# A change to a kernel

A Trainium2 kernel in Tile for eight cores. Each change is traced through the code before it is run; then its result is given, and at the end why.

## The inputs

From the reference program:

~~~python
D_MODEL = 1024
BATCH = 1
SEQ = 1024
DEPTH = 1
CHUNK = 64
EPS = 1e-6
DN_HEADS = 4
DN_DK = 128
DN_DV = 128
DN_QK_W = DN_HEADS * DN_DK
DN_V_W = DN_HEADS * DN_DV
DN_QKV_W = 2 * DN_QK_W + DN_V_W
CONV_WIDTH = 4
SWA_Q_HEADS = 8
SWA_KV_HEADS = 2
SWA_HEAD_DIM = 64
SWA_Q_W = SWA_Q_HEADS * SWA_HEAD_DIM
SWA_KV_W = SWA_KV_HEADS * SWA_HEAD_DIM
SWA_WINDOW = 128
SWA_WINDOW_CHUNKS = SWA_WINDOW // CHUNK
PEER_HEADS = 8
PEER_N_KEYS = 128
PEER_N_EXPERTS = PEER_N_KEYS * PEER_N_KEYS
PEER_D_KEY = 256
PEER_D_HALF = PEER_D_KEY // 2
PEER_TOPK = 16
PEER_TOKEN_BLOCK = 128
IN_SIZES = (DN_QKV_W, DN_HEADS, DN_HEADS, DN_V_W, SWA_Q_W, SWA_KV_W, SWA_KV_W, D_MODEL, D_MODEL)
IN_WIDTH = sum(IN_SIZES)
kernel_name = 'hybrid_deltanet_swa_peer_block'
_drawn_inputs = setup_float32
def setup_float32(seed: int = 0) -> dict:
    key = jax.random.key(0)
    ks = jax.random.split(key, 24)
    f32 = jnp.float32
    L = DEPTH
    D = D_MODEL
    def nrm(k, shape, scale):
        return jax.random.normal(k, shape, f32) * scale
    dt = jnp.exp(jax.random.uniform(ks[8], (L, DN_HEADS), f32, math.log(1e-3), math.log(1e-1)))
    return {
        'x': nrm(ks[0], (BATCH, SEQ, D), 1.0),
        'c': nrm(ks[1], (BATCH, D), 1.0),
        'ada_w': nrm(ks[2], (L, D, 6 * D), 0.5 * D ** -0.5),
        'ada_b': nrm(ks[3], (L, 6 * D), 0.02),
        'norm1_gain': 1.0 + nrm(ks[4], (L, D), 0.02),
        'w_in': nrm(ks[5], (L, D, IN_WIDTH), D ** -0.5),
        'conv_w': nrm(ks[6], (L, DN_QKV_W, CONV_WIDTH), CONV_WIDTH ** -0.5),
        'dn_a_log': jnp.log(jax.random.uniform(ks[7], (L, DN_HEADS), f32, 1.0, 16.0)),
        'dn_dt_bias': dt + jnp.log(-jnp.expm1(-dt)),
        'dn_out_gain': 1.0 + nrm(ks[9], (L, DN_DV), 0.02),
        'swa_sinks': nrm(ks[10], (L, SWA_Q_HEADS), 1.0),
        'w_dn_up': nrm(ks[11], (L, DN_V_W, D), DN_V_W ** -0.5),
        'w_swa_up': nrm(ks[12], (L, SWA_Q_W, D), SWA_Q_W ** -0.5),
        'w_out': nrm(ks[13], (L, D, D), D ** -0.5),
        'norm2_gain': 1.0 + nrm(ks[14], (L, D), 0.02),
        'peer_w_q': nrm(ks[15], (L, D, PEER_HEADS * PEER_D_KEY), D ** -0.5),
        'peer_sub_keys': nrm(ks[16], (L, PEER_HEADS, 2, PEER_N_KEYS, PEER_D_HALF), PEER_D_HALF ** -0.5),
        'peer_u': nrm(ks[17], (L, PEER_N_EXPERTS, D), D ** -0.5),
        'peer_v': nrm(ks[18], (L, PEER_N_EXPERTS, D), PEER_HEADS ** -0.5),
        'final_gain': 1.0 + nrm(ks[19], (D,), 0.02),
    }
def setup_float32(seed=0):
    import zlib
    import numpy as np
    out = dict(_drawn_inputs(seed))
    spreads = {}
    factors = {'ada_b': 3.793,
     'norm1_gain': 8.0,
     'dn_out_gain': 8.0,
     'swa_sinks': 8.0,
     'norm2_gain': 51.134,
     'final_gain': 7.845}
    for name, (base, spread) in spreads.items():
        noise = np.random.default_rng([zlib.crc32(name.encode()), seed]).standard_normal(out[name].shape)
        drawn = base * np.exp(spread * noise) if base else spread * noise
        out[name] = __import__('jax').numpy.asarray(drawn.astype(out[name].dtype))
    for name, factor in factors.items():
        out[name] = (out[name] * factor).astype(out[name].dtype)
    return out
def setup_inputs():
    return {k: jnp.asarray(v).astype(jnp.bfloat16) for k, v in setup_float32(0).items()}
~~~

## The kernel

This version passes the check below. Parts that the changes do not touch are left out, as marked.

~~~python
from contextlib import ExitStack
import ml_dtypes
import numpy as np
import concourse.bass as bass
from concourse import mybir
F32, BF, F16 = mybir.dt.float32, mybir.dt.bfloat16, mybir.dt.float16
I32, U32, U16 = mybir.dt.int32, mybir.dt.uint32, mybir.dt.uint16
ACT = mybir.ActivationFunctionType
ALU = mybir.AluOpType
AX = mybir.AxisListType.X
GROUPS = [list(range(8))]
ALL8 = ("core_a", "core_b", "hbm")
EPS = 1e-6
def input_shard_spec():
    return {
        "ada_w": (None, None, ALL8),
        "ada_b": (None, ALL8),
        "peer_u": (None, ALL8, None),
        "peer_v": (None, ALL8, None),
    }
def _consts():
    p = np.arange(128)[:, None]
# ... lines 23 to 43 left out
def kernel(tc, ins, outs):
# ... lines 45 to 51 left out
    V = nc.vector
    G = nc.gpsimd
    with ExitStack() as top:
        cp = top.enter_context(tc.tile_pool(name="cp", bufs=1))
        psp = top.enter_context(tc.tile_pool(name="psp", bufs=8, space=bass.MemoryType.PSUM))
        def bank(shape, dt=F32):
            n = int(np.prod(shape[1:]))
            t = psp.tile([128, 2048 // mybir.dt.size(dt)], dt, tag="bank", name="bank")
            ap = t[:, 0:n]
            if len(shape) == 3:
                ap = ap.rearrange("p (a b) -> p a b", a=shape[1])
            return ap
        ar = top.enter_context(tc.tile_pool(name="ar", bufs=1))
        ARENA = 187
        def A(off, shape, dt, name):
            size = int(np.prod(shape[1:])) * mybir.dt.size(dt)
            assert off * 1024 + size <= ARENA * 1024, name
            return ar.tile(shape, dt, name=name, offset=int(off * 1024))
        def bump(start, end):
            cur = [start * 1024]
            def alloc(shape, dt, name):
                size = int(np.prod(shape[1:])) * mybir.dt.size(dt)
                o = cur[0]
                cur[0] += (size + 31) // 32 * 32
                assert cur[0] <= end * 1024, (name, cur[0] / 1024)
                return ar.tile(shape, dt, name=name, offset=o)
            return alloc
        act_copy = nc.scalar.copy
        dve_copy = V.tensor_copy
        ET = mybir.EngineType
        top.enter_context(tc.manual_schedule(engines={ET.PE, ET.DVE, ET.Activation, ET.SP}))
        a_idp, a_blob, a_fl = _consts()
        idp = cp.tile([128, 256], BF, name="idp")
        blob = cp.tile([128, 1664], BF, name="blob")
        vec = cp.tile([24, 128], BF, name="vec")
        vec2 = cp.tile([14, 128], BF, name="vec2")
        flg = cp.tile([128, 2], F32, name="flg")
# ... lines 89 to 99 left out
        QH = bump(80, 112)
# ... lines 101 to 104 left out
        def xload(i):
            nc.sync.dma_start(xh[:, 1 + 2 * i:3 + 2 * i, :], xin[bass.ds(half * 512 + 256 * i, 256), :].rearrange("(a p) d -> p a d", p=128))
        nc.sync.dma_start(idp[:], nc.inline_tensor(a_idp, "idp_t")[:, :])
        adw = ins["ada_w"][0].rearrange("(k p) c -> p k c", p=128)
        def adaload(i):
            nc.sync.dma_start(ada[:, 2 * i:2 * i + 2, :], adw[:, 2 * i:2 * i + 2, :])
# ... lines 111 to 120 left out
        def wqkv_load(ct, k0=0, k1=8):
            nc.sync.dma_start(wqkv[:, k0:k1, ct * 128:(ct + 1) * 128], win[:, k0:k1, bass.ds(ct * 512 + head * 128, 128)])
        mhalf = cp.tile([128, 8], F32, name="mhalf")
        G.memset(mhalf[:], -0.5)
        onesbf = cp.tile([128, 128], BF, name="onesbf")
        G.memset(onesbf[:], 1.0)
        epst = cp.tile([128, 2], F32, name="epst")
        G.memset(epst[:, 0:1], EPS)
        G.memset(epst[:, 1:2], -0.5 * float(np.log(128.0)))
        cw = cp.tile([128, 3, 4], BF, name="cw")
        adt = cp.tile([128, 8], BF, name="adt")
        snk = cp.tile([128, 8], BF, name="snk")
        gdn128 = cp.tile([128, 128], BF, name="gdn128")
        gate_t = cp.tile([128, 16], F16, name="gate_t")
        wqkv_load(1)
        def loads_before_mod():
            wqkv_load(0)
            nc.sync.dma_start(cw[:], ins["conv_w"][0].rearrange("(a r) j -> r a j", a=3)[bass.ds(head * 128, 128), :, :])
            nc.sync.dma_start(wab[:], win[:, :, 1536:1544])
            nc.sync.dma_start(flg[:], nc.inline_tensor(a_fl, "flg_t")[bass.ds(pid, 1), :, :].rearrange("o p f -> p (o f)"))
        def loads_after_mod():
            nc.sync.dma_start(adt[:, 0:4], ins["dn_a_log"][0, :].partition_broadcast(128))
            nc.sync.dma_start(adt[:, 4:8], ins["dn_dt_bias"][0, :].partition_broadcast(128))
            wqkv_load(2)
            nc.sync.dma_start(blob[:], nc.inline_tensor(a_blob, "blob_t")[:, :])
            nc.sync.dma_start(snk[:], ins["swa_sinks"][0, :].partition_broadcast(128))
            nc.sync.dma_start(gdn128[:], ins["dn_out_gain"][0, :].partition_broadcast(128))
        def w_cols(c0, n):
            return (8, n), win[:, :, c0:c0 + n]
# ... lines 150 to 164 left out
        W = {}
        def wload(*names):
            for name in names:
                off, ((a, b), src) = jobs[name]
                W[name] = A(off, [128, a, b], BF, name)
                nc.sync.dma_start(W[name][:], src)
        DL = bump(112, 151)
        xown = DL([128, 1024], BF, "xown")
        xoT = cp.tile([128, 8, 128], BF, name="xoT")
        ptb = [bank([128, 2, 512], F16) for _ in range(4)]
        pth = bank([128, 8, 64], F16)
        ssq = cp.tile([128, 5], F32, name="ssq")
        rs = cp.tile([128, 5], F32, name="rs")
# ... lines 178 to 181 left out
        def norm_stat(i):
            n = 64 if i == 0 else 128
            xi = xh[0:n, i, :]
            if i in (2, 4):
                V.scalar_tensor_tensor(junk2[:], xi, 1.0, xi, ALU.mult, ALU.mult, accum_out=ssq[:, i:i + 1])
            else:
                act(junk[0:n, :], xi, ACT.Square, accum_out=ssq[0:n, i:i + 1])
        def norm_rs(i, w=1):
            n, c = 64 if i == 0 else 128, slice(i, i + w)
            V.tensor_scalar(ssq[0:n, c], ssq[0:n, c], 1.0 / 1024, EPS, ALU.mult, ALU.add)
            G.tensor_tensor(rs[0:n, c], ssq[0:n, c], mhalf[0:n, 0:w], ALU.pow)
        def norm_scale(i, xn):
            n = 64 if i == 0 else 128
            V.tensor_scalar(xn[0:n, :], xh[0:n, i, :], rs[0:n, i:i + 1], None, ALU.mult)
        def norm_post(i, xn):
            for k in range(8):
                if i == 0:
                    nc.tensor.transpose(pth[:, k, :], xn[0:64, k * 128:(k + 1) * 128], id16[0:64, 0:64])
                else:
                    nc.tensor.transpose(ptb[k // 2][:, k % 2, (i - 1) * 128:i * 128], xn[:, k * 128:(k + 1) * 128], id16)
        vT = cp.tile([128, 38], F32, name="vT")
        sc = cp.tile([128, 8], F16, name="sc")
        pvec = bank([128, 38], BF)
        pwarm = bank([128, 512])
        def warm(n):
            for _ in range(n):
                mm(pwarm[:, 0:256], id_bf, idp[:], start=True, stop=True)
# ... lines 209 to 212 left out
        def mod_mm(k0, k1):
            for k in range(k0, k1):
                for i in range(6):
                    mm(pmod[:, i:i + 1], ada[:, k, i * 128:(i + 1) * 128], sc[:, k:k + 1], start=k == 0 and i == 0, stop=k == 7 and i == 5)
        mod_mm(0, 4)
        warm(14)
# ... lines 219 to 225 left out
        norm_rs(3, 2)
        dve_copy(vT[:], pvec)
        norm_post(1, xns[1])
        norm_post(2, xns[0])
# ... lines 230 to 232 left out
        modo = cp.tile([128, 6], F32, name="modo")
        V.tensor_tensor(modo[:], pmod, vT[:, 24:30], ALU.add)
        modr = cp.tile([128, 8, 6], F32, name="modr")
        def exchange(dst, src, pat, **kw):
            with tc.collective(replica_groups=GROUPS, shared_outs=[dst], sems=1) as cc:
                (recv,) = cc.sems
                inc = cc.remote_dma_broadcast_einops(dst, src, remote_sem=recv, **{kw["kind"]: pat})
                cc.wait_inc(recv, inc, acquire=[dst])
        def allgather(dst, src, pat):
            exchange(dst, src, pat, kind="repeat")
        def alltoall(dst, src, pat):
            exchange(dst, src, pat, kind="rearrange")
# ... lines 245 to 259 left out
        gs1 = cp.tile([128, 8], F32, name="gs1")
        V.scalar_tensor_tensor(gs1[:], mod[:, 8:16], 1.0, vT[:, 8:16], ALU.add, ALU.mult)
        for k in range(8):
            o, i = hT[:, k, 64:576], ptb[k // 2][:, k % 2, :]
            if k in (2, 3, 6):
                act(o, i, ACT.Identity, bias=mod[:, k:k + 1], scale=gs1[:, k:k + 1])
            else:
                V.tensor_scalar(o, i, gs1[:, k:k + 1], mod[:, k:k + 1], ALU.mult, ALU.add)
        norm_scale(0, xns[0])
        wload("sq", "skv")
        nc.sync.dma_start(xown[:], xin[bass.ds(pid * 128, 128), :])
        wload("g0", "g1", "z", "g2")
        htmp = A(44, [128, 8, 64], F32, "htmp")
        gs2 = cp.tile([128, 8], F32, name="gs2")
        def halo():
            norm_post(0, xns[0])
            V.tensor_tensor(htmp[:], pth, gs1[:].unsqueeze(2).to_broadcast([128, 8, 64]), ALU.mult)
            V.tensor_tensor(hT[:, :, 0:64], htmp[:], mod[:, 0:8].unsqueeze(2).to_broadcast([128, 8, 64]), ALU.add)
            V.scalar_tensor_tensor(gs2[:], mod[:, 32:40], 1.0, vT[:, 16:24], ALU.add, ALU.mult)
            G.tensor_copy(hO[:], hT[:, :, bass.ds(head * 128, 192)])
        OW = bump(151, 183)
# ... lines 281 to 288 left out
        MG = bump(154, 166)
# ... lines 290 to 296 left out
        UT = A(0, [128, 16, 8, 128], BF, "UT")
# ... lines 298 to 300 left out
        nmx = cp.tile([128, 8], F32, name="nmx")
        den = cp.tile([128, 8], F32, name="den")
        snf = cp.tile([128, 8], F32, name="snf")
        ngm = cp.tile([128, 8], F32, name="ngm")
        es = cp.tile([128, 8], F32, name="es")
        held, issued = [], [False]
        def freed(name):
            if issued[0]:
                wload(name)
            else:
                held.append(name)
        def gate(name, dst):
            w = W[name]
            p = bank([128, 512])
            for k in range(8):
                mm(p, hO[:, k, 64:192], w[:, k, :], start=k == 0, stop=k == 7)
                if k % 2 and k < 7:
                    yield
            act(dst, p, ACT.Tanh, scale=0.5)
            if name == "z":
                V.scalar_tensor_tensor(dst, dst, 1.0, p, ALU.add, ALU.mult)
                G.tensor_scalar(dst, dst, 0.5, None, ALU.mult)
                G.tensor_tensor(gz[:], dst.rearrange("p (a b) -> p a b", a=4), gdn128[:].unsqueeze(1).to_broadcast([128, 4, 128]), ALU.mult)
            else:
                G.tensor_scalar(dst, dst, 0.5, 0.5, ALU.mult, ALU.add)
            yield
        def fillers():
            w = W["sq"]
            psq = bank([128, 4, 128])
            for i in range(4):
                for k in range(8):
                    mm(psq[:, i, :], w[:, k, i * 128:(i + 1) * 128], hO[:, k, 64:192], start=k == 0, stop=k == 7)
                if i == 1:
                    yield
            act_copy(sqT[:], psq)
            wload("g3")
            yield
            w = W["skv"]
# ... lines 339 to 341 left out
            for kv in range(2):
                act_copy(skT[0:64, 0, kv, :], psk[kv * 64:kv * 64 + 64, :])
                dve_copy(skT[64:128, 1, kv, :], psk[kv * 64:kv * 64 + 64, :])
            yield
            psv = bank([128, 2, 128])
            for k in range(8):
                mm(psv[:, 0, :], hO[:, k, 0:128], w[:, k, 128:256], start=k == 0, stop=k == 7)
            for k in range(8):
                mm(psv[0:64, 1, :], hO[:, k, 128:192], w[:, k, 128:256], start=k == 0, stop=k == 7)
            act_copy(sv[:, 0, :], psv[:, 0, :])
            dve_copy(sv[0:64, 1, :], psv[0:64, 1, :])
            wload("wsu")
            yield
            yield from gate("g0", sgd[:, 0:512])
            yield from gate("g1", sgd[:, 512:1024])
            V.tensor_tensor(es[:], ngm[:], snf[:], ALU.subtract)
            act(es[:], es[:], ACT.Exp)
            V.tensor_tensor(den[:], den[:], es[:], ALU.add)
            V.reciprocal(den[:], den[:])
            for hb in range(2):
                pt0 = bank([128, 4, 128], F16)
                pt1 = bank([128, 4, 128], F16)
                for h in range(4):
                    nc.tensor.transpose(pt0[:, h, :], pr[:, hb * 4 + h, 0:128], id16)
                for h in range(4):
                    nc.tensor.transpose(pt1[0:64, h, :], pr[:, hb * 4 + h, 128:192], id16)
                act_copy(prT[:, hb * 4:hb * 4 + 4, 0, :], pt0)
                dve_copy(prT[0:64, hb * 4:hb * 4 + 4, 1, :], pt1[0:64])
                yield
            p = bank([128, 8, 128], BF)
            for k in range(8):
                nc.tensor.transpose(p[:, k, :], xown[:, k * 128:(k + 1) * 128], id_bf)
            dve_copy(xoT[:], p)
            yield
            pos = bank([128, 8, 64])
            for h in range(8):
                kv = slice((h // 4) * 64, (h // 4 + 1) * 64)
                mm(pos[:, h, :], prT[:, h, 0, :], sv[:, 0, kv], start=True, stop=False)
                mm(pos[:, h, :], prT[:, h, 1, :], sv[:, 1, kv], start=False, stop=True)
            V.tensor_tensor(osw[:], pos, den[:].unsqueeze(2).to_broadcast([128, 8, 64]), ALU.mult)
            yield
            yield from gate("g2", sgs[:, 0:512])
            pt = bank([128, 4, 128], F16)
            oswf = osw[:].rearrange("p a b -> p (a b)")
            for j in range(4):
                nc.tensor.transpose(pt[:, j, :], oswf[:, j * 128:(j + 1) * 128], id16)
            act_copy(oswT[:], pt)
            yield
        def s_fillers():
            for i in range(4):
                pb = bank([128, 2, 192])
                for j in range(2):
                    mm(pb[:, j, :], sqT[:, i, :], skT[:, j, i // 2, :], start=True, stop=False)
                    mm(pb[:, j, :], id_bf, smask[:], start=False, stop=True)
                V.tensor_reduce(nmx[:, 2 * i:2 * i + 2], pb, AX, ALU.max)
                V.scalar_tensor_tensor(ngm[:, 2 * i:2 * i + 2], nmx[:, 2 * i:2 * i + 2], -0.125, snf[:, 2 * i:2 * i + 2], ALU.mult, ALU.min)
                yield
                for j in range(2):
                    h = 2 * i + j
                    act(pr[:, h, :], pb[:, j, :], ACT.Exp, bias=ngm[:, h:h + 1], scale=0.125, accum_out=den[:, h:h + 1])
            yield
        def u_fillers():
            for i in range(4):
                un = W[f"u{i}"]
                for j in range(8):
                    p = bank([128, 4, 128], BF)
                    for k in range(4):
                        kk = (j % 2) * 4 + k
                        nc.tensor.transpose(p[:, k, :], un[:, j // 2, kk * 128:(kk + 1) * 128], id_bf)
                    UEVAC(UT[:, 4 * i + j // 2, (j % 2) * 4:(j % 2) * 4 + 4, :], p)
                    if j == 7 and i == 0:
                        freed("wq2")
                    yield
        nue = [0]
        def UEVAC(o, i):
            nue[0] += 1
            (act_copy if nue[0] % 3 == 0 or nue[0] > 10 else dve_copy)(o, i)
        def fill_sk():
            sk = W["sk"]
            ps = [bank([128, 8, 128], BF) for _ in range(2)]
            for n in range(2):
                for j in range(8):
                    nc.tensor.transpose(ps[n][:, j, :], sk[:, n * 8 + j, :], id_bf)
            def ev():
                for n in range(2):
                    dve_copy(sbT[:, n * 8:(n + 1) * 8, :], ps[n])
            return ev
        gens = {"f": fillers(), "u": u_fillers(), "s": s_fillers(), "z": gate("z", zth[:])}
        def fill(n=1, g="f"):
            for _ in range(n):
                next(gens[g], None)
        yT, pre, pcs = {}, {}, {}
        phalo = bank([128, 3, 4])
        nT = {}
        pps = {}
        def proj_mm(ct, n0=0, n1=8):
            if n0 == 0:
                pps[ct] = bank([128, 512])
            for n in range(n0, n1):
                k = (0, 2, 1, 3, 4, 5, 6, 7)[n]
                mm(pps[ct], wqkv[:, k, ct * 128:(ct + 1) * 128], hT[:, k, 64:576], start=n == 0, stop=n == 7)
        def proj_ev(ct):
            pre[ct] = QH([128, 516], F16, f"pre{ct}")
            dve_copy(pre[ct][:, 3:515], pps[ct])
        def proj_halo(cts):
            for ct in cts:
                for k in range(8):
                    mm(phalo[:, ct, 0:3], wqkv[:, k, ct * 128:(ct + 1) * 128], hT[:, k, 61:64], start=k == 0, stop=k == 7)
        def halo_ev(ct):
            V.tensor_scalar(pre[ct][:, 0:3], phalo[:, ct, 0:3], flg[:, 0:1], None, ALU.mult)
        def conv(ct):
            pc = bank([128, 512])
            for j in range(4):
                mm(pc, diag[:, ct * 4 + j, :], pre[ct][:, j:j + 512], start=j == 0, stop=j == 3)
            y = QH([128, 512], F16, f"yT{ct}")
            yT[ct] = y
            if ct == 2:
                vth = DL([128, 512], F32, "vth")
                act(vth[:], pc, ACT.Tanh, scale=0.5)
                V.scalar_tensor_tensor(y[:], vth[:], 1.0, pc, ALU.add, ALU.mult)
                return
            act(y[:], pc, ACT.Silu)
            if ct < 2:
                sq = QH([128, 512], BF, f"sq{ct}")
                V.tensor_tensor(sq[:], y[:], y[:], ALU.mult)
                pcs[ct] = sq
        lrs = {}
        def l2n_ln(ct):
            pq = bank([128, 512])
            mm(pq, onesbf[:], pcs[ct][:], start=True, stop=True)
            lrs[ct] = QH([128, 512], F32, f"lr{ct}")
            act(lrs[ct][:], pq, ACT.Ln, bias=epst[:, 0:1])
        def l2n_exp(ct):
            lr = lrs[ct]
            if ct == 0:
                act(lr[:], lr[:], ACT.Exp, scale=-0.5, bias=epst[:, 1:2])
            else:
                act(lr[:], lr[:], ACT.Exp, scale=-0.5)
            if ct == 1:
                l2n_mul(1)
        def l2n_mul(ct):
            n = DL([128, 512], F16, f"nT{ct}")
            V.tensor_tensor(n[:], yT[ct][:], lrs[ct][:], ALU.mult)
            nT[ct] = n
        proj_mm(1)
        proj_ev(1)
        halo()
        proj_mm(0)
        proj_ev(0)
        proj_halo((1, 0))
# ... lines 492 to 497 left out
        abs_ = cp.tile([128, 4, 8], F32, name="abs_")
        dve_copy(abs_[:], pab)
        av = cp.tile([128, 4], F32, name="av")
        bv = cp.tile([128, 4], F32, name="bv")
        hd = cp.tile([128, 2], F32, name="hd")
        dve_copy(av[:].unsqueeze(2), abs_[:, :, bass.ds(head, 1)])
        dve_copy(bv[:].unsqueeze(2), abs_[:, :, bass.ds(head + 4, 1)])
        dve_copy(hd[:, 0:1], adt[:, bass.ds(head, 1)])
        dve_copy(hd[:, 1:2], adt[:, bass.ds(head + 4, 1)])
        beta = cp.tile([128, 4], F32, name="beta")
        nbeta = cp.tile([128, 4], F32, name="nbeta")
# ... lines 509 to 511 left out
        sp1 = cp.tile([128, 4], F32, name="sp1")
        sp2 = cp.tile([128, 4], F32, name="sp2")
        ld = cp.tile([128, 4], F32, name="ld")
# ... lines 515 to 524 left out
        ea = cp.tile([128, 1], F32, name="ea")
# ... lines 526 to 537 left out
        gg = cp.tile([128, 16], F32, name="gg")
        V.tensor_scalar(gg[:, 0:4], pg[:, 0:4], -1.0, None, ALU.mult)
        V.tensor_tensor(gg[:, 4:8], pg[:, 4:8], gg[:, 0:4], ALU.add)
        eg = cp.tile([128, 12], F32, name="eg")
# ... lines 542 to 562 left out
        def bc4(m):
            return m.unsqueeze(1).to_broadcast([128, 4, 128])
        zbuf = {t: [DL([128, 4, 128], F16, f"{t}{i}") for i in range(2)] for t in ("z", "zt", "P")}
        zo, Pt, Wt, TT = (DL([128, 4, 128], F16, t) for t in ("zo", "Pt", "Wt", "TT"))
        z, P = zbuf["z"][0], zbuf["P"][0]
        V.tensor_tensor(z[:], tz[:], bc4(maskd), ALU.mult)
        G.tensor_tensor(zo[:], tz[:], bc4(masko), ALU.mult)
        l2n_ln(0)
        l2n_exp(0)
        act(eg[:, 0:8], pg, ACT.Exp)
        act(eg[:, 8:12], gg[:, 4:8], ACT.Exp)
        eG = DL([128, 512], F32, "eG")
        act(eG[:], pgb.rearrange("p a b -> p (a b)"), ACT.Exp)
        nc.scalar.preload_act_table_set("exp_and_others")
        kN = DL([128, 4, 128], F16, "kN")
        vN = DL([128, 4, 128], F16, "vN")
        EV = (act_copy, dve_copy)
        def transp2(src, t, h, ev=None):
            pt = bank([128, 2, 128], F16)
            for i in range(2):
                nc.tensor.transpose(pt[:, i, :], src[:, 2 * h + i, :], id16)
            (ev or EV[h])(t[:, 2 * h:2 * h + 2, :], pt)
        def mul2(pairs, t, h, ev=None):
            pt = bank([128, 2, 128])
            for i in range(2):
                c = 2 * h + i
                for n, (a, b) in enumerate(pairs):
                    mm(pt[:, i, :], a if a is id16 else a[:, c, :], b[:, c, :], start=n == 0, stop=n == len(pairs) - 1)
            (ev or EV[h])(t[:, 2 * h:2 * h + 2, :], pt)
        zt = zbuf["zt"][0]
        fill(2)
        for h in range(2):
            transp2(z, zt, h, dve_copy)
        V.tensor_tensor(P[:], z[:], bc4(id16), ALU.add)
        pkn = bank([128, 4, 128], F16)
        for c in range(4):
            nc.tensor.transpose(pkn[:, c, :], kT[:, c * 128:(c + 1) * 128], id16)
        aT = DL([128, 4, 128], F16, "aT")
        qdT = DL([128, 512], F16, "qdT")
        ke = DL([128, 4, 128], F16, "ke")
        kd = DL([128, 4, 128], F16, "kd")
        for lvl in range(5):
            nz, nzt, nP = (zbuf[t][(lvl + 1) % 2] for t in ("z", "zt", "P"))
            for h in range(2):
                mul2([(z, zt)], nzt, h)
                if lvl < 4:
                    mul2([(zt, z)], nz, h, act_copy)
            fill(1, "s" if lvl in (1, 2, 4) else "f")
            if lvl == 0:
                dve_copy(kN[:], pkn)
                V.tensor_tensor(eg[:, 8:12], eg[:, 8:12], beta[:], ALU.mult)
            if lvl == 1:
                l2n_mul(0)
                qT = nT[0]
            if lvl == 3:
                conv(2)
            if lvl == 4:
                vTt = yT[2]
                pvn = bank([128, 4, 128], F16)
                for c in range(4):
                    nc.tensor.transpose(pvn[:, c, :], vTt[:, c * 128:(c + 1) * 128], id16)
                act(vN[:], pvn, ACT.Copy, scale=0.5)
            if lvl == 2:
                G.tensor_tensor(qdT[:], qT[:], eG[:], ALU.mult)
                for c in range(4):
                    G.tensor_scalar(ke[:, c, :], kN[:, c, :], eg[:, c:c + 1], None, ALU.mult)
                for c in range(4):
                    G.tensor_scalar(kd[:, c, :], kN[:, c, :], eg[:, 8 + c:9 + c], None, ALU.mult)
            for h in range(2):
                pt = bank([128, 2, 128])
                for i in range(2):
                    mm(pt[:, i, :], nzt[:, 2 * h + i, :], P[:, 2 * h + i, :], start=True, stop=True)
                V.tensor_tensor(nP[:, 2 * h:2 * h + 2, :], pt, P[:, 2 * h:2 * h + 2, :], ALU.add)
                if h == 0:
                    fill()
            z, zt, P = nz, nzt, nP
        for h in range(2):
            transp2(P, Pt, h)
        pqk = bank([128, 4, 128])
        for c in range(4):
            s = slice(c * 128, (c + 1) * 128)
            mm(pqk[:, c, :], kT[:, s], qT[:, s], start=True, stop=True)
        def aT_mul(c):
            V.scalar_tensor_tensor(aT[:, c, :], pqk[:, c, :], beta[:, c:c + 1], gam[:, c, :], ALU.mult, ALU.mult)
        fill(1, "s")
        for h in range(2):
            mul2([(zo, Pt)], Wt, h)
        aT_mul(0)
        fill()
        for h in range(2):
            mul2([(id16, P), (Wt, P)], TT, h)
        aT_mul(1)
        fill()
        wT = DL([128, 4, 128], F16, "wT")
        wload("wdu", "wou0", "wou1", "u0")
        for h in range(2):
            pwt = bank([128, 2, 128])
            for i in range(2):
                mm(pwt[:, i, :], ke[:, 2 * h + i, :], TT[:, 2 * h + i, :], start=True, stop=True)
            o = wT[:, 2 * h:2 * h + 2, :]
            if h:
                V.tensor_scalar(o, pwt, -1.0, None, ALU.mult)
            else:
                act(o, pwt, ACT.Copy, scale=-1.0)
        aT_mul(2)
        fill()
        fill(1, "s")
        sts = [DL([128, 256], F16, f"st{i}") for i in range(2)]
        vns = [DL([128, 256], F16, f"vn{i}") for i in range(2)]
        osend = DL([128, 8, 256], F16, "osend")
        sall = DL([128, 8, 128], F16, "sall")
        G.memset(osend[:], 0.0)
        st = sts[0]
        G.memset(st[:, 0:128], 0.0)
        G.tensor_scalar(st[:, 128:256], id16, flg[:, 0:1], None, ALU.mult)
        for c in range(4):
            s = slice(c * 128, (c + 1) * 128)
            pv = bank([128, 256])
            mm(pv[:, 0:128], TT[:, c, :], vN[:, c, :], start=True, stop=False)
            mm(pv[:, 0:128], wT[:, c, :], st[:, 0:128], start=False, stop=True)
            mm(pv[:, 128:256], wT[:, c, :], st[:, 128:256], start=True, stop=True)
            vn = vns[c % 2]
            dve_copy(vn[:], pv)
            if c == 0:
                aT_mul(3)
            fill(1, "fz"[c == 0])
            po = bank([128, 256])
            ps2 = bank([128, 256])
            mm(ps2, kd[:, c, :], vn[:], start=True, stop=True)
            mm(po[:, 0:128], qdT[:, s], st[:, 0:128], start=True, stop=False)
            mm(po[:, 0:128], aT[:, c, :], vn[:, 0:128], start=False, stop=True)
            mm(po[:, 128:256], st[:, 128:256], qdT[:, s], start=True, stop=False)
            mm(po[:, 128:256], vn[:, 128:256], aT[:, c, :], start=False, stop=True)
            n16 = sts[(c + 1) % 2]
            V.scalar_tensor_tensor(n16[:], st[:], eg[:, 4 + c:5 + c], ps2, ALU.mult, ALU.add)
            st = n16
            act_copy(osend[:, bass.ds(half * 4 + c, 1), :], po.unsqueeze(1))
            fill(1, "fz"[c != 1])
        orcv = cp.tile([128, 8, 256], F16, name="orcv")
        with tc.collective(replica_groups=GROUPS, shared_outs=[sall[:], orcv[:]], sems=2) as cc:
            r0, r1 = cc.sems
            inc0 = cc.remote_dma_broadcast_einops(orcv[:], osend[:], remote_sem=r0, rearrange="R p S f -> S p R f")
            inc1 = cc.remote_dma_broadcast_einops(sall[:], st[:, 0:128], remote_sem=r1, repeat="R p f -> S p R f")
            cc.wait_inc(r0, inc0, acquire=[orcv[:]])
            cc.wait_inc(r1, inc1, acquire=[sall[:]])
        nc.sync.dma_start(gate_t[0:1, 8:16], sall[0:1, 0, 0:8])
        issued[0] = True
        wload("wq0", "u1", *held)
        fill(30)
        g3f = gate("g3", sgs[:, 512:1024])
        for _ in range(2):
            next(g3f)
        fill(2, "u")
        wdu, wou = W["wdu"], (W["wou0"], W["wou1"])
        def transp4(src, t, ev):
            pt = bank([128, 4, 128], F16)
            for c in range(4):
                nc.tensor.transpose(pt[:, c, :], src[:, c, :], id16)
            ev(t[:], pt)
        pofs = [bank([128, 2, 128]) for _ in range(2)]
        for h in range(4):
            mm(pofs[h // 2][:, h % 2, :], id16, orcv[:, h, 0:128], start=True, stop=False)
            mm(pofs[h // 2][:, h % 2, :], id16, orcv[:, 4 + h, 0:128], start=False, stop=False)
            mm(pofs[h // 2][:, h % 2, :], orcv[:, h, 128:256], sall[:, h, :], start=False, stop=False)
            mm(pofs[h // 2][:, h % 2, :], orcv[:, 4 + h, 128:256], sall[:, h, :], start=False, stop=True)
        oss = cp.tile([128, 4], F32, name="oss")
        osq = MG([128, 4, 128], F32, "osq")
        ojk = MG([128, 128], F32, "ojk")
        for h in range(4):
            act(ojk[:], pofs[h // 2][:, h % 2, :], ACT.Square, accum_out=oss[:, h:h + 1])
        V.tensor_scalar(oss[:], oss[:], 1.0 / 128, EPS, ALU.mult, ALU.add)
        G.tensor_tensor(oss[:], oss[:], mhalf[:, 0:4], ALU.pow)
        for i in range(2):
            V.tensor_tensor(osq[:, 2 * i:2 * i + 2, :], pofs[i], gz[:, 2 * i:2 * i + 2, :], ALU.mult)
        for _ in g3f:
            pass
        freed("sk")
        wsu = W["wsu"]
        pws = [bank([128, 512]) for _ in range(2)]
        def wsu_mm(n, i):
            mm(pws[n], oswT[:, i, :], wsu[:, i, n * 512:(n + 1) * 512], start=i == 0, stop=i == 3)
        def sgy_mul(n):
            V.tensor_tensor(sgy[:, n * 512:(n + 1) * 512], pws[n], sgs[:, n * 512:(n + 1) * 512], ALU.mult)
        for i in range(4):
            wsu_mm(0, i)
        for i in range(4):
            wsu_mm(1, i)
        freed("wq1")
        og = MG([128, 4, 128], F16, "og")
        ogT = MG([128, 4, 128], F16, "ogT")
        for h in range(2):
            V.tensor_scalar(og[:, h, :], osq[:, h, :], oss[:, h:h + 1], None, ALU.mult)
            act(og[:, 2 + h, :], osq[:, 2 + h, :], ACT.Copy, scale=oss[:, 2 + h:3 + h])
        transp2(og, ogT, 1)
        transp2(og, ogT, 0)
        sgy_mul(0)
        fill(1, "u")
        mg = MG([128, 1024], F16, "mg")
        mgT = MG([128, 8, 128], F16, "mgT")
        pmg = [bank([128, 2, 128]) for _ in range(4)]
        def mg_t(n, src, last):
            for i in range(2):
                mm(pmg[n][:, i, :], src[:, n * 256 + i * 128:n * 256 + (i + 1) * 128], id16, start=not last and i == 0, stop=last and i == 1)
            if last:
                act_copy(mgT[:, n * 2:n * 2 + 2, :], pmg[n])
        def wdu_mm(n):
            p = bank([128, 256])
            for i in range(4):
                mm(p, ogT[:, i, :], wdu[:, i, n * 256:(n + 1) * 256], start=i == 0, stop=i == 3)
            V.tensor_tensor(mg[:, n * 256:(n + 1) * 256], p, sgd[:, n * 256:(n + 1) * 256], ALU.mult)
        wdu_mm(0)
        wdu_mm(1)
        sgy_mul(1)
        mg_t(0, sgy, False)
        mg_t(1, sgy, False)
        wdu_mm(2)
        wdu_mm(3)
        freed("wq3")
        mg_t(0, mg, True)
        mg_t(1, mg, True)
        mg_t(2, sgy, False)
        mg_t(3, sgy, False)
        x1T = cp.tile([128, 8, 128], F32, name="x1T")
        sq16 = MG([128, 8, 128], BF, "sq16")
        dg = MG([128, 128], F32, "dg")
        h2n = OW([128, 8, 128], F32, "h2n")
        pw = [bank([128, 4, 128]) for _ in range(2)]
        def wou_mm(d, k):
            mm(pw[d // 4][:, d % 4, :], wou[d // 4][:, k, (d % 4) * 128:(d % 4 + 1) * 128], mgT[:, k, :], start=k == 0 and d % 4 == 0, stop=k == 7 and d % 4 == 3)
        for d in range(8):
            for k in range(2):
                wou_mm(d, k)
        mg_t(2, mg, True)
        mg_t(3, mg, True)
        for d in range(8):
            for k in range(2, 4):
                wou_mm(d, k)
        for h in range(2):
            for d in range(4 * h, 4 * h + 4):
                for k in range(4, 8):
                    wou_mm(d, k)
            for n in (2 * h, 2 * h + 1):
                for d in (2 * n, 2 * n + 1):
                    V.scalar_tensor_tensor(x1T[:, d, :], pw[h][:, d % 4, :], mod[:, 16 + d:17 + d], xoT[:, d, :], ALU.mult, ALU.add)
                act(sq16[:, n * 2:n * 2 + 2, :], x1T[:, n * 2:n * 2 + 2, :], ACT.Square)
        fill(4, "u")
        pss = bank([128, 1])
        for d in range(8):
            mm(pss, sq16[:, d, :], onesbf[:, 0:1], start=d == 0, stop=d == 7)
        xss = cp.tile([128, 2], F32, name="xss")
        V.tensor_scalar(xss[:, 0:1], pss, 1.0 / 1024, EPS, ALU.mult, ALU.add)
        G.tensor_tensor(xss[:, 1:2], xss[:, 0:1], mhalf[:, 0:1], ALU.pow)
        fill(4, "u")
        V.tensor_scalar(dg[:], id32, xss[:, 1:2], None, ALU.mult)
        rsb = bank([128, 1, 128])
        mm(rsb[:, 0, :], ones32, dg[:], start=True, stop=True)
        sk_ev = fill_sk()
        h2T = cp.tile([128, 8, 128], F16, name="h2T")
        for n in range(4):
            d2 = slice(n * 2, n * 2 + 2)
            V.tensor_tensor(h2n[:, d2, :], x1T[:, d2, :], rsb.to_broadcast([128, 2, 128]), ALU.mult)
            for i in range(2):
                k = n * 2 + i
                if i == 0 or n == 2:
                    act(h2T[:, k, :], h2n[:, k, :], ACT.Identity, bias=mod[:, 24 + k:25 + k], scale=gs2[:, k:k + 1])
                else:
                    (G if n == 0 else V).tensor_scalar(h2T[:, k, :], h2n[:, k, :], gs2[:, k:k + 1], mod[:, 24 + k:25 + k], ALU.mult, ALU.add)
        vsrc = ins["peer_v"][0].rearrange("(m p) d -> p m d", p=128)
        h2A = A(112, [128, 8, 1024], F16, "h2A")
        h2f = h2T[:].rearrange("p a b -> p (a b)")
        with tc.collective(replica_groups=GROUPS, shared_outs=[h2A[:]], sems=2) as cc:
            incs = [cc.remote_dma_broadcast_einops(h2A[:, :, i * 512:(i + 1) * 512], h2f[:, i * 512:(i + 1) * 512], remote_sem=cc.sems[i], repeat="R p f -> S p R f") for i in range(2)]
            for i in range(2):
                cc.wait_inc(cc.sems[i], incs[i], acquire=[h2A[:]])
        TK = bump(128, 151)
        TK2 = bump(128, 136)
        PB = bump(151, 187)
        scs = TK([128, 16, 128], F32, "scs")
        qps = [TK([128, 4, 128], F16, f"qp{i}") for i in range(2)]
        qps += [TK([128, 4, 128], F16, f"qp{i}") for i in range(2, 4)]
        def scores(b):
            p2 = bank([128, 4, 128])
            for i in range(4):
                mm(p2[:, i, :], qps[b][:, i, :], sbT[:, b * 4 + i, :], start=True, stop=True)
            act_copy(scs[:, b * 4:b * 4 + 4, :], p2)
        for b in range(4):
            p = bank([128, 4, 128])
            for i in range(4):
                for k in range(8):
                    mm(p[:, i, :], W[f"wq{b}"][:, k, i * 128:(i + 1) * 128], h2T[:, k, :], start=k == 0, stop=k == 7)
            act_copy(qps[b][:], p)
            if b == 0:
                sk_ev()
            if b:
                scores(b - 1)
        scores(3)
        Vw0 = A(96, [128, 16, 512], BF, "Vw0")
        for i in range(2):
            nc.sync.dma_start(Vw0[:, 8 * i:8 * i + 8, :], vsrc[:, 8 * i:8 * i + 8, 0:512])
        wload("u2", "u3")
        actTs = {}
        def actm(m):
            i = m // 4
            if i not in actTs:
                actTs[i] = A(48 + 8 * i, [128, 4, 1024], F16, f"actT{i}")
            return actTs[i][:, m % 4, :]
        h2v = h2A[:].rearrange("p r (k t) -> p k r t", k=8)
        sn = [0]
        def s_units(cnt):
            for _ in range(cnt):
                m, n = sn[0] // 2, sn[0] % 2
                sn[0] += 1
                p = bank([128, 512])
                for k in range(8):
                    mm(p, UT[:, m, k, :], h2v[:, k, 4 * n:4 * n + 4, :], start=k == 0, stop=k == 7)
                act(actm(m)[:, n * 512:(n + 1) * 512], p, ACT.Gelu)
                fill(1, "u")
        svl = TK([128, 16, 16], F32, "svl")
        six = TK([128, 16, 16], U32, "six")
        tmps = [TK([128, 128], F32, f"tmp{i}") for i in range(2)]
        for r in range(16):
            V.max(svl[:, r, 0:8], scs[:, r, :])
            tmp = tmps[r % 2]
            V.match_replace(tmp[:], svl[:, r, 0:8], scs[:, r, :], -3.0e38)
            V.max(svl[:, r, 8:16], tmp[:])
            V.max_index(six[:, r, 0:8], svl[:, r, 0:8], scs[:, r, :])
            V.max_index(six[:, r, 8:16], svl[:, r, 8:16], scs[:, r, :])
        sif = TK([128, 16, 16], F32, "sif")
        V.tensor_copy(sif[:], six[:])
        sv4 = svl[:].rearrange("p (h s) k -> p h s k", s=2)
        si4 = sif[:].rearrange("p (h s) k -> p h s k", s=2)
        i1s = TK([128, 8, 16], F32, "i1s")
        V.tensor_scalar(i1s[:], si4[:, :, 0, :], 128.0, 512.0, ALU.mult, ALU.add)
        NC_ = 50
        cand = TK([128, 8, NC_], F32, "cand")
        code = TK([128, 8, NC_], F32, "code")
        off = 0
        for a in range(8):
            nb = 16 // (a + 1)
            V.tensor_tensor(cand[:, :, off:off + nb], sv4[:, :, 1, 0:nb], sv4[:, :, 0, a:a + 1].to_broadcast([128, 8, nb]), ALU.add)
            G.tensor_tensor(code[:, :, off:off + nb], si4[:, :, 1, 0:nb], i1s[:, :, a:a + 1].to_broadcast([128, 8, nb]), ALU.add)
            off += nb
        V.tensor_tensor(cand[:, :, off:off + 8], sv4[:, :, 0, 8:16], sv4[:, :, 1, 0:1].to_broadcast([128, 8, 8]), ALU.add)
        G.tensor_tensor(code[:, :, off:off + 8], i1s[:, :, 8:16], si4[:, :, 1, 0:1].to_broadcast([128, 8, 8]), ALU.add)
        cv = TK([128, 8, 16], F32, "cv")
        for h in range(8):
            V.max(cv[:, h, 0:8], cand[:, h, :])
            tmp2 = tmps[h % 2][:, 0:NC_]
            V.match_replace(tmp2, cv[:, h, 0:8], cand[:, h, :], -3.0e38)
            V.max(cv[:, h, 8:16], tmp2)
        m_bc = cv[:, :, 0:1].to_broadcast([128, 8, NC_])
        t_bc = cv[:, :, 15:16].to_broadcast([128, 8, NC_])
        e16 = TK([128, 8, 16], F32, "e16")
        V.tensor_tensor(e16[:], cv[:], cv[:, :, 0:1].to_broadcast([128, 8, 16]), ALU.subtract)
        ec = TK2([128, 8, NC_], F32, "ec")
        V.tensor_tensor(ec[:], cand[:], m_bc, ALU.subtract)
        s_units(13)
        act(e16[:], e16[:], ACT.Exp)
        act(ec[:], ec[:], ACT.Exp)
        msk = TK2([128, 8, NC_], F32, "msk")
        V.tensor_tensor(msk[:], cand[:], t_bc, ALU.is_ge)
        ci = TK2([128, 8, NC_], I32, "ci")
        wi = TK2([128, 8, NC_], I32, "wi")
        V.tensor_copy(ci[:], code[:])
        V.tensor_scalar(ci[:], ci[:], 15, None, ALU.logical_shift_left)
        zs = TK([128, 8], F32, "zs")
        V.tensor_reduce(zs[:], e16[:], AX, ALU.add)
        V.reciprocal(zs[:], zs[:])
        w16 = TK2([128, 8, NC_], F16, "w16")
        V.tensor_tensor(w16[:], ec[:], zs[:].unsqueeze(2).to_broadcast([128, 8, NC_]), ALU.mult)
        V.tensor_copy(wi[:], w16[:].bitcast(U16))
        V.tensor_tensor(ci[:], ci[:], wi[:], ALU.bitwise_or)
        key = TK([128, 8, NC_], F32, "key")
# ... lines 936 to 963 left out
        def g_dve():
            g = gn[0]
            if g == 32:
                return
            gn[0] += 1
            o1, o2 = o1s[g % 4], o2s[g % 4]
            for t in range(4):
                tt = g * 4 + t
                V.tensor_scalar(o1[:, t, :], iota, tT[:, 0, tt:tt + 1], None, ALU.is_equal)
                V.tensor_scalar(o2[:, t, :], iota, tT[:, 1, tt:tt + 1], tT[:, 2, tt:tt + 1], ALU.is_equal, ALU.mult)
            oq.append((g, o1, o2))
        def g_group():
# ... lines 976 to 984 left out
            t0 = (g * 4) % 32
            act_copy(gsend[:, :, t0:t0 + 4].rearrange("p i t -> p t i"), p)
            if g % 8 == 7:
                gr.append(A(32 + 8 * (g // 8 % 2), [128, 8, 512], F16, f"gr{g // 8}"))
                alltoall(gr[g // 8][:], gsend[:].rearrange("p i t -> p (i t)").rearrange("p (s f) -> p s f", s=8), "R p S f -> S p R f")
            g_dve()
        def av4(m, q):
            return actm(m).rearrange("p (r t) -> p r t", r=8)[:, :, q * 32:(q + 1) * 32]
        def gate_mul(q, ms):
            gv = gr[q][:].rearrange("p r (m t) -> p m r t", m=16)
            for m in ms:
                a = av4(m, q)
                V.tensor_tensor(a, a, gv[:, m, :, :], ALU.mult)
# ... lines 998 to 1022 left out
        def finish_sum(q):
            x2s = ygs[q % 2]
            V.tensor_reduce(x2s[:], prec[q][:].rearrange("p r (j t) -> p j t r", j=8), AX, ALU.add)
            psum_q[q] = x2s[:]
        def finish_sum_part(q, n0, n1):
            p = bank([128, n1 - n0, 32])
            for r in range(8):
                mm(p.rearrange("p a b -> p (a b)"), id16, prec[q][:, r, n0 * 32:n1 * 32], start=r == 0, stop=r == 7)
            return p
        ytp, sqp = (PB([128, 8, 64], BF, n) for n in ("ytp", "sqp"))
        sq3 = PB([128, 8, 32], BF, "sq3")
        def fin_yt(q):
            if q < 2:
                c = slice(q * 32, (q + 1) * 32)
                return ytp[:, :, c], sqp[:, :, c]
            return yts[q % 2][:], (sqt, sq3)[q % 2][:]
        def fin_x2(q, p, n0, n1):
            P_ = slice(q * 32, (q + 1) * 32)
            d, w = slice(n0, n1), n1 - n0
            x2T = ygs[q % 2]
            yT_, sq_ = fin_yt(q)
            V.tensor_tensor(x2T[:, d, :], p, mod[:, 40 + n0:40 + n1].unsqueeze(2).to_broadcast([128, w, 32]), ALU.mult)
            V.tensor_tensor(x2T[:, d, :], x2T[:, d, :], x1T[:, d, P_], ALU.add)
            act(sq_[:, d, :], x2T[:, d, :], ACT.Square)
            V.tensor_tensor(yT_[:, d, :], x2T[:, d, :], vT[:, 30 + n0:30 + n1].unsqueeze(2).to_broadcast([128, w, 32]), ALU.mult)
        def fin_pe(P_, yT_, sq_, pz, pt, n0, n1):
            for i in range(n0, n1):
                mm(pz[P_, :], sq_[:, i, :], onesbf[:, 0:1], start=i == 0, stop=i == 7)
            for i in range(n0, n1):
                nc.tensor.transpose(pt[i // 4][P_, i % 4, :], yT_[:, i, :], id_bf)
        def fin_out(P_, pz, pt):
            V.tensor_scalar(fss[P_, 0:1], pz[P_, :], 1.0 / 1024, EPS, ALU.mult, ALU.add)
            G.tensor_tensor(fss[P_, 1:2], fss[P_, 0:1], mhalf[P_, 0:1], ALU.pow)
            V.tensor_scalar(yo[P_, 0:512], pt[0][P_].rearrange("p a b -> p (a b)"), fss[P_, 1:2], None, ALU.mult)
            act(yo[P_, 512:1024], pt[1][P_].rearrange("p a b -> p (a b)"), ACT.Copy, scale=fss[P_, 1:2])
            allgather(yall[P_, :, :], yo[P_, :], "R p f -> S p R f")
            nc.sync.dma_start(outv[P_], yall[P_, :, :])
        def fin_banks():
            return bank([128, 1]), [bank([128, 4, 128], BF) for _ in range(2)]
        PQ = {1: slice(0, 64), 2: slice(64, 96), 3: slice(96, 128)}
        for q in range(4):
            part = parts[q % 2]
            fin = None
            for j in range(8):
                g_group()
                p = bank([128, 8, 32])
                vw = Vw0 if j < 4 else Vw1
                for m in range(16):
                    mm(p, vw[:, m, (j % 4) * 128:(j % 4 + 1) * 128], av4(m, q), start=m == 0, stop=m == 15)
                act_copy(part[:, :, j, :], p)
                if q < 3 and j in (5, 6):
                    gate_mul(q + 1, range(8 * (j - 5), 8 * (j - 5) + 8))
                if q > 0 and j == 2:
                    finish_sum(q - 1)
                    fin_x2(q - 1, psum_q[q - 1], 0, 8)
                if (q, j) in ((2, 5), (3, 3)):
                    fin = fin_banks()
                    yT_, sq_ = (ytp[:], sqp[:]) if q == 2 else fin_yt(2)
                    fin_pe(PQ[q - 1], yT_, sq_, *fin, 0, 8)
                    fin_out(PQ[q - 1], *fin)
                if q == 3 and j == 5:
                    prec[q] = precs[q % 2]
                    alltoall(prec[q][:, :, 0:192], part[:, :, 0:6, :].rearrange("p s j t -> p s (j t)"), "R p S f -> S p R f")
            if q < 3:
                prec[q] = precs[q % 2]
                alltoall(prec[q][:], part[:].rearrange("p s j t -> p s (j t)"), "R p S f -> S p R f")
            else:
                alltoall(prec[q][:, :, 192:256], part[:, :, 6:8, :].rearrange("p s j t -> p s (j t)"), "R p S f -> S p R f")
        fin = fin_banks()
# ... lines 1092 to 1096 left out
~~~

## The check

Each version is built for the chip and then run in the instruction-level simulator with its race detector on. The run must end, and the outputs must be finite and agree with the reference within bounds. A version can fail by a data race, a semaphore race, a deadlock, NaN or inf, wrong values, a read of memory that it has not written, or a refusal by the build. The simulator fills memory that was never written with NaN and refuses most reads of bytes that still belong to an earlier tile. Tile gives a tile its slot at its first write; tiles of one tag take their slots in the order in which the code first writes them, while other ready work may be reordered; a deadlock over slots is found when the kernel is built.

## Change 1, to the kernel above

~~~diff
--- before.py
+++ after.py
@@ -415,7 +415,7 @@
         nue = [0]
         def UEVAC(o, i):
             nue[0] += 1
-            (act_copy if nue[0] % 3 == 0 or nue[0] > 10 else dve_copy)(o, i)
+            (act_copy if nue[0] % 3 == 0 or nue[0] > 15 else dve_copy)(o, i)
         def fill_sk():
             sk = W["sk"]
             ps = [bank([128, 8, 128], BF) for _ in range(2)]
@@ -636,6 +636,7 @@
                 if h == 0:
                     fill()
             z, zt, P = nz, nzt, nP
+        fill()
         for h in range(2):
             transp2(P, Pt, h)
         pqk = bank([128, 4, 128])
@@ -665,7 +666,7 @@
             else:
                 act(o, pwt, ACT.Copy, scale=-1.0)
         aT_mul(2)
-        fill()
+        fill(1, "z")
         fill(1, "s")
         sts = [DL([128, 256], F16, f"st{i}") for i in range(2)]
         vns = [DL([128, 256], F16, f"vn{i}") for i in range(2)]
@@ -697,7 +698,7 @@
             V.scalar_tensor_tensor(n16[:], st[:], eg[:, 4 + c:5 + c], ps2, ALU.mult, ALU.add)
             st = n16
             act_copy(osend[:, bass.ds(half * 4 + c, 1), :], po.unsqueeze(1))
-            fill(1, "fz"[c != 1])
+            fill(1, "fz"[c in (1, 2)])
         orcv = cp.tile([128, 8, 256], F16, name="orcv")
         with tc.collective(replica_groups=GROUPS, shared_outs=[sall[:], orcv[:]], sems=2) as cc:
             r0, r1 = cc.sems
@@ -805,7 +806,7 @@
                 for d in (2 * n, 2 * n + 1):
                     V.scalar_tensor_tensor(x1T[:, d, :], pw[h][:, d % 4, :], mod[:, 16 + d:17 + d], xoT[:, d, :], ALU.mult, ALU.add)
                 act(sq16[:, n * 2:n * 2 + 2, :], x1T[:, n * 2:n * 2 + 2, :], ACT.Square)
-        fill(4, "u")
+        fill(5, "u")
         pss = bank([128, 1])
         for d in range(8):
             mm(pss, sq16[:, d, :], onesbf[:, 0:1], start=d == 0, stop=d == 7)
@@ -849,17 +850,20 @@
             p = bank([128, 4, 128])
             for i in range(4):
                 for k in range(8):
+                    if b == i == 0 and k in (2, 4, 5):
+                        fill(1, "u")
                     mm(p[:, i, :], W[f"wq{b}"][:, k, i * 128:(i + 1) * 128], h2T[:, k, :], start=k == 0, stop=k == 7)
             act_copy(qps[b][:], p)
             if b == 0:
                 sk_ev()
             if b:
                 scores(b - 1)
+        fill(1, "u")
         scores(3)
+        wload("u2", "u3")
         Vw0 = A(96, [128, 16, 512], BF, "Vw0")
         for i in range(2):
             nc.sync.dma_start(Vw0[:, 8 * i:8 * i + 8, :], vsrc[:, 8 * i:8 * i + 8, 0:512])
-        wload("u2", "u3")
         actTs = {}
         def actm(m):
             i = m // 4
~~~

### Trace

1. The hunks in order.
 - `UEVAC`: the threshold moves from 10 to 15, which changes the engine of some evacuations into `UT`.
 - A `fill()` is added before `transp2(P, Pt, h)` and advances generator `f`.
 - After `aT_mul(2)` the fill becomes `z` instead of `f`.
 - In the scan's last fill, `"fz"[c != 1]` becomes `"fz"[c in (1, 2)]`.
 - `fill(4, "u")` becomes `fill(5, "u")`.
 - Three `u` fills enter the `b == 0` matmuls and one goes before `scores(3)`; `wload("u2", "u3")` moves ahead of `Vw0`.
 The tag `bank` (8 slots), arena tiles and `cp` tiles such as `den` are touched. No semaphore or shape changes.

2. Does `UEVAC` stay legal? Units 11, 13 and 14 move from ScalarE to VectorE, while 12 and 15 stay on ScalarE (multiples of 3). Both engines read PSUM and write SBUF. VectorE already takes units 1, 2, 4 and so on, with the same bf16 operands, so it closes.

3. Is generator `z` still finished before `gz` is read? `gate` yields at k=1, 3, 5 and at its end, so four calls are needed. Old calls: c=0 twice, c=2, c=3. New calls: one after `aT_mul(2)`, c=0 first fill, c=1 second, c=2 second. That is four, ending before the collective. `osq` reads `gz` much later.

4. Does `f` run ahead of `s`? By its yields, f1-f2 are `psq`, f3 keys, f4 `psv`, f5-f8 g0, f9-f12 g1, f13 the `es`/`den` work with the first transposes of `pr`, f14 the second, f15 `xoT`, f16 `pos`, f17-f20 g2, f21 `oswT`. f13 needs `den` and `ngm` for all eight heads and `pr` for heads 0 to 3; s5 finishes `den`.
 Calls up to the end of the levels: 2 + 2 + 5 = 9. The added fill is f10; after `aT_mul(0)` comes f11 and after `aT_mul(1)` f12. Then one `z`, then `fill(1, "s")`. The `s` calls are levels 1, 2, 4, then after `pqk`, then here, so this is s5, which issues the last two exponentials. f13 comes at c=0's second fill, after s5. A further early `f` call would have broken this; the replaced one keeps the margin.

5. The rest of the scan: c=1 gives f14 and z, c=2 gives f15 and z, c=3 gives f16 and f17. f17 opens g2's bank and stops after k=1. `fill(30)` resumes it; no other bank is opened between, and `sgs` and `oswT` are written before `wsu_mm`. `hO` and `W["g2"]` were loaded earlier.

6. Can bank slots deadlock? From `pqk`, first writes run: `pqk`, the s4 bank, Wt 2, TT 2, pwt 2, then `z` as ninth, while `pqk` lives until `aT_mul(3)`. A strict ring would block here. In the kernel before the change the ninth was `pv` at c=0, also ahead of `aT_mul(3)`, and it built, so a free slot is taken. Live at `z`: `pqk`, the s4 bank and `z`, since Wt, TT and pwt are already evacuated. Later `z` coexists with `pv`, `po`, `ps2` and at most two transposes, below eight.

7. Do the fills inside the wq0 group disturb it? They occur at i=0 before k=2, 4, 5. `p` is its own bank, and transposes go to other banks, so a cleared zero region (the PSUM page of the Trainium skill puts it at one bank × the written quadrants) cannot reach `p`. Live: `ps` 2, `p`, three `u` banks: six at most. Evacuations 13, 14 precede `sk_ev` on VectorE, and 15 precedes the `qps` copy on ScalarE, so neither queue waits on a later one.

8. Unit counts: 2 + 1 + 5 = 8, then 4 gives 12, three more 15, one more 16. Unit 8 now falls in the first group and calls `freed("wq2")` there, with `issued` already true. That load follows all reads of `u0`. `W["wq2"]` exists before b=2. Units 9-16 read `u1`, loaded after the scan.

9. Is `W["u2"]` set when unit 17 asks? Unit 17 is the first fill in `s_units`, after the moved `wload`. The offsets in `jobs` are left out; yet all traced reads of wq and `sk` still precede the loads, and `Vw0`, at 96-112 KiB, was live alongside `u2` and `u3` before too. `UT` is filled for m=0..7 before `s_units(13)` reads m=0..6.

10. The riskiest new access is f13's read of `den` at c=0, closed by `fill(1, "s")` just before the scan. Left-out lines hold the offsets of `zth` and `gz`, written one chunk earlier; nothing printed contradicts that. The forecast is a pass.

Verdict before the run: it passes the check (chance of passing: 91 in 100).

### Result

The version passed the check.

## Why change 1 passed

A near version read memory that it had not written, or went out of bounds:

~~~text
concourse.bass_interp.WorkerFailure: Worker process crashed during simulation: 1 (exit code 1), 2 (exit code 1), 3 (exit code 1), 4 (exit code 1), 5 (exit code 1), 6 (exit code 1), 7 (exit code 1), 8 (exit code 1)
Worker 1 raised RuntimeError: Attempt to read data for sbuf tensor den_375 (id: 65) accessed memory that's partially uninitialized
(The other workers' errors are in this exception's `raised`, and on stderr.)
~~~

From that version to this one:

~~~diff
--- before.py
+++ after.py
@@ -667,5 +667,5 @@
                 act(o, pwt, ACT.Copy, scale=-1.0)
         aT_mul(2)
-        fill()
+        fill(1, "z")
         fill(1, "s")
         sts = [DL([128, 256], F16, f"st{i}") for i in range(2)]
@@ -699,5 +699,5 @@
             st = n16
             act_copy(osend[:, bass.ds(half * 4 + c, 1), :], po.unsqueeze(1))
-            fill(1, "fz"[c != 1])
+            fill(1, "fz"[c in (1, 2)])
         orcv = cp.tile([128, 8, 256], F16, name="orcv")
         with tc.collective(replica_groups=GROUPS, shared_outs=[sall[:], orcv[:]], sems=2) as cc:
~~~

The change could most easily have broken at the order of generators `f` and `s`. The 13th advance of `f` runs `V.tensor_tensor(den[:], den[:], es[:], ALU.add)` and the first transposes of `pr`. It therefore needs `den` for all eight heads. The exponentials with `accum_out=den[:, h:h + 1]` for heads 6 and 7 are issued only by the fifth `s` advance, the `fill(1, "s")` after `aT_mul(2)`.

With the added `fill()` before `transp2(P, Pt, h)`, `f` has advanced 9 + 1 + 1 + 1 = 12 times when `aT_mul(2)` is reached. In the passing version the next call is `fill(1, "z")`, then the fifth `s` advance. The 13th `f` advance comes at the second fill of c=0.

The near version kept `fill()` there. That made it the 13th `f` advance, one line ahead of the last exponentials, with only columns 0 to 5 of `den` written. The message names exactly that: sbuf tensor den_375 "partially uninitialized".

The other differing line, `"fz"[c in (1, 2)]`, keeps `z` at four advances in all. The rule comes from the message and the code: the simulator refuses a VectorE read such as this one of bytes not yet written, and the issue order in the Python text decides who reads first.

On a chip. No chip run of this version is shown, and a pass in the simulator leaves that open.

The trace in hindsight. The forecast was right. Step 4 decided it: it counted twelve `f` advances before the replaced fill, put the 13th after the last `s` advance, and said that a further early `f` call "would have broken this". The near version's run shows just that.

Step 7 is false in "six at most": `rsb` is still read for n=3 of the `h2n` loop, which nothing orders before the third added fill, so seven banks can be live. Seven still fit in eight slots.

Step 6 undercounts live banks, because it takes evacuations as done once they are issued. Nothing orders the evacuations of the two `pwt` banks, or the `Tanh` that frees g1's bank, before the first matmul of `z`, so six banks can be live there instead of three. The transposes of f13 and f14 can also be live together, four instead of two, which with `z`, `pv` and the previous `po` makes seven. Both counts fit in eight slots.

Step 6 also inferred free-slot behaviour from the earlier kernel having built; the pass settles that this version has no slot deadlock. Steps 9 and 10 rested partly on left-out offsets of `jobs`, `zth` and `gz`; the pass shows no fault there in the simulator.

To carry over. When filler calls of several Python generators are moved or added, recount every generator's advances up to each call, and check that the advance that reads a tile (here the 13th of `f`, reading `den`) comes after the advance of the other generator that writes its last columns.
